# A change to a kernel

A Trainium2 kernel in Tile for eight cores. Each change is traced through the code before it is run; then its result is given, and at the end why.

## The inputs

From the reference program:

~~~python
D_MODEL = 1024
BATCH = 1
SEQ = 1024
DEPTH = 1
CHUNK = 64
EPS = 1e-6
GDN_HEADS = 4
GDN_DK = 128
GDN_DV = 128
GDN_CONV = 4
ATT_HEADS = 8
ATT_DH = 64
ATT_BAND = 9
REL_CLIP = 128
D_FF = 2816
FFN_CONV = 3
KEY_A = GDN_HEADS * GDN_DK
VAL_A = GDN_HEADS * GDN_DV
WIDTH_B = ATT_HEADS * ATT_DH
IN_SIZES = (KEY_A, KEY_A, VAL_A, VAL_A, GDN_HEADS, GDN_HEADS,
            WIDTH_B, WIDTH_B, WIDTH_B, D_MODEL, D_MODEL)
IN_SPLITS = tuple(sum(IN_SIZES[:i + 1]) for i in range(len(IN_SIZES) - 1))
D_IN = sum(IN_SIZES)
CONV_A = 2 * KEY_A + VAL_A
kernel_name = "hybrid_gdn_bandattn_convffn"
_drawn_inputs = setup_float32
def setup_float32(seed: int = 0) -> dict:
    key = jax.random.key(0)
    ks = jax.random.split(key, 20)
    f32 = jnp.float32
    nrm = lambda k, shape, s: jax.random.normal(k, shape, f32) * s
    gain = lambda k, shape: 1.0 + 0.02 * jax.random.normal(k, shape, f32)
    dt = jnp.exp(jax.random.uniform(ks[4], (DEPTH, GDN_HEADS), f32, np.log(1e-3), np.log(1e-1)))
    return {
        "x": nrm(ks[0], (BATCH, SEQ, D_MODEL), 1.0),
        "norm_mix_w": gain(ks[1], (DEPTH, D_MODEL)),
        "w_in": nrm(ks[2], (DEPTH, D_MODEL, D_IN), D_MODEL ** -0.5),
        "conv_qkv_w": nrm(ks[3], (DEPTH, GDN_CONV, CONV_A), GDN_CONV ** -0.5),
        "a_log": jnp.log(jax.random.uniform(ks[5], (DEPTH, GDN_HEADS), f32, 1.0, 16.0)),
        "dt_bias": dt + jnp.log(-jnp.expm1(-dt)),
        "gdn_norm_w": gain(ks[6], (DEPTH, GDN_DV)),
        "w_branch_a": nrm(ks[7], (DEPTH, VAL_A, D_MODEL), VAL_A ** -0.5),
        "w_branch_b": nrm(ks[8], (DEPTH, WIDTH_B, D_MODEL), WIDTH_B ** -0.5),
        "rel_bias": nrm(ks[9], (DEPTH, ATT_HEADS, 2 * REL_CLIP + 1), 0.5),
        "w_out": nrm(ks[10], (DEPTH, D_MODEL, D_MODEL), D_MODEL ** -0.5),
        "norm_ffn_w": gain(ks[11], (DEPTH, D_MODEL)),
        "w_up": nrm(ks[12], (DEPTH, D_MODEL, 2 * D_FF), D_MODEL ** -0.5),
        "conv_ffn_w": nrm(ks[13], (DEPTH, FFN_CONV, 2 * D_FF), FFN_CONV ** -0.5),
        "conv_ffn_b": nrm(ks[14], (DEPTH, 2 * D_FF), 0.02),
        "w_down": nrm(ks[15], (DEPTH, D_FF, D_MODEL), D_FF ** -0.5),
        "norm_final_w": gain(ks[16], (D_MODEL,)),
    }
def setup_float32(seed=0):
    import zlib
    import numpy as np
    out = dict(_drawn_inputs(seed))
    spreads = {}
    factors = {'norm_mix_w': 4.481,
     'gdn_norm_w': 7.719,
     'norm_ffn_w': 13.458,
     'conv_ffn_b': 13.927,
     'norm_final_w': 8.202,
     'rel_bias': 3.069}
    for name, (base, spread) in spreads.items():
        noise = np.random.default_rng([zlib.crc32(name.encode()), seed]).standard_normal(out[name].shape)
        drawn = base * np.exp(spread * noise) if base else spread * noise
        out[name] = __import__('jax').numpy.asarray(drawn.astype(out[name].dtype))
    for name, factor in factors.items():
        out[name] = (out[name] * factor).astype(out[name].dtype)
    return out
def setup_inputs():
    return {k: jnp.asarray(v).astype(jnp.bfloat16) for k, v in setup_float32(0).items()}
~~~

## The kernel

This version passes the check below.

~~~python
import numpy as np
import ml_dtypes
import concourse.bass as bass
from concourse import mybir
BF = mybir.dt.bfloat16
F32 = mybir.dt.float32
ACT = mybir.ActivationFunctionType
ALU = mybir.AluOpType
AX = mybir.AxisListType
GROUPS = [list(range(8))]
EPS = 1e-6
def input_shard_spec():
    return {}
def _constants():
    i = np.arange(128)
    a, b = i[:, None], i[None, :]
    mats = [
        a == b,
        a + b == 127,
        a <= b,
        a > b,
        np.ones((128, 128)),
        (a > b) & (a // 8 == b // 8),
        (a < b) & (a // 8 == b // 8),
    ]
    for s in (8, 16, 32, 64):
        mats.append(((b // s) % 2 == 1) & (a // s == b // s - 1))
    far = np.zeros((128, 384))
    far[0, :] = 1
    far[1, :64] = 1
    cm = np.zeros((128, 128))
    cm[1, 64:] = -30000.0
    neg = -1e30
    mats += [np.where((a > b) & (a // 8 == b // 8), 0, neg), np.where(a <= b, 0, neg), -1.0 * (a <= b)]
    mats += [far, cm]
    return np.concatenate([np.asarray(m, np.float32) for m in mats], axis=1).astype(ml_dtypes.bfloat16)
def kernel(tc, ins, outs):
    nc = tc.nc
    out = outs[0]
    pid = nc.partition_id()
    half = pid % 2
    head = pid // 2
    hoff = half * 512
    consts_np = _constants()
    cdram = nc.inline_tensor(consts_np, name="cmats")
    sel_np = np.zeros((8, 128, 2), np.float32)
    for r in range(8):
        sel_np[r, :, 0] = r % 2
        sel_np[r, :, 1] = r // 2
    seld = nc.inline_tensor(sel_np, name="coresel")
    scratch = nc.dram_tensor("relscratch", [1, 385], BF)
    from contextlib import ExitStack
    with ExitStack() as es:
        cp = es.enter_context(tc.sbuf_pool(name="cp", bufs=1))
        wp = es.enter_context(tc.sbuf_pool(name="wp", bufs=1))
        ps = es.enter_context(tc.psum_pool(name="ps", bufs=1))
        def T(pool, shape, dt, name, **kw):
            return pool.tile(shape, dt, name=name, **kw)
        def gps(shape=(128, 512), dt=F32):
            return ps.tile(list(shape), dt, name="gmm", tag="g", bufs=2)
        def fps(shape=(128, 512), dt=F32):
            return ps.tile(list(shape), dt, name="fmm", tag="f", bufs=1)
        def mps(shape=(128, 512), dt=F32):
            return ps.tile(list(shape), dt, name="pmm", tag="m", bufs=2)
        def dps(shape=(128, 512), dt=F32):
            return ps.tile(list(shape), dt, name="dmm", tag="d", bufs=2)
        def aps(shape=(128, 512), dt=F32):
            return ps.tile(list(shape), dt, name="amm", tag="a", bufs=1)
        def mm(o, l, r, start, stop):
            return nc.tensor.matmul(o, lhsT=l, rhs=r, start=start, stop=stop, skip_group_check=True)
        def after(later, earlier):
            tc.add_manual_dep(later.ins, earlier.ins.name, mybir.DependencyInfo(mybir.DependencyClass.NoSync, mybir.DependencyReason.DATA), reason="issue order")
        def a2a(dst, src, pattern, stream, rep=False):
            with tc.collective(replica_groups=GROUPS, shared_outs=[dst], sems=1, stream=stream) as cc:
                (r,) = cc.sems
                kw = dict(repeat=pattern) if rep else dict(rearrange=pattern)
                inc = cc.remote_dma_broadcast_einops(dst, src, remote_sem=r, **kw)
                cc.wait_inc(r, inc, acquire=[dst])
        nc.scalar.preload_act_table_set("exp_and_others")
        idt = T(cp, [128, 128], BF, "idt")
        ident = idt[:]
        CM = T(cp, [128, consts_np.shape[1] - 128], BF, "cmat")
        anti = CM[:, 0:128]
        mI = CM[:, 128:256]
        mS = CM[:, 256:384]
        ones = CM[:, 384:512]
        bd = CM[:, 512:640]
        bdT = CM[:, 640:768]
        levT = [CM[:, 768 + 128 * i:896 + 128 * i] for i in range(4)]
        ngA = CM[:, 1280:1408]
        ngT = CM[:, 1408:1536]
        nmI = CM[:, 1536:1664]
        far = CM[:, 1664:2048]
        cmb = T(cp, [128, 128], BF, "cmb")
        early = tc.sbuf_pool(name="early", bufs=1)
        ep = early.__enter__()
        xt = T(ep, [128, 1024], BF, "xt")
        xin = ins["x"][0]
        w_in = ins["w_in"][0].rearrange("(k p) c -> p k c", p=128)
        WGm = [T(ep, [128, 8, 128], BF, f"WG{m}") for m in range(4)]
        WAv = T(ep, [128, 8, 72], BF, "WAv")
        vecA = T(cp, [8, 128], BF, "vecA")
        vecB = T(cp, [12, 128], BF, "vecB")
        vecC = T(cp, [1, 128], BF, "vecC")
        vecF = T(cp, [64, 128], BF, "vecF")
        sel = T(cp, [128, 2], F32, "sel")
        hsc = T(cp, [128, 2], BF, "hsc")
        gate_dma = []
        def sdma(out, in_):
            d = nc.sync.dma_start(out=out, in_=in_)
            if gate_dma:
                after(d, gate_dma[0])
            return d
        def load_wg(m, base):
            return sdma(WGm[m][:], w_in[:, :, bass.ds(base + head * 128, 128)])
        sdma(xt[:], xin[bass.ds(pid * 128, 128), :])
        sdma(idt[:], cdram[:, 0:128])
        sdma(vecA[:], ins["norm_mix_w"][0].rearrange("(k p) -> k p", p=128))
        load_wg(1, 512)
        sdma(WAv[:, :, 64:72], w_in[:, :, 2048:2056])
        sdma(WAv[:, :, 0:64], w_in[:, :, bass.ds(2056 + 1024 + pid * 64, 64)])
        for m in (1, 0, 2):
            sdma(vecB[4 * m:4 + 4 * m, :], ins["conv_qkv_w"][0][:, bass.ds(m * 512 + head * 128, 128)])
        sdma(CM[:, 0:512], cdram[:, 128:640])
        sdma(CM[:, 1280:1664], cdram[:, 1408:1792])
        sdma(hsc[:, 0:1], ins["a_log"][0:1, bass.ds(head, 1)].to_broadcast([128, 1]))
        sdma(hsc[:, 1:2], ins["dt_bias"][0:1, bass.ds(head, 1)].to_broadcast([128, 1]))
        sdma(sel[:], seld[bass.ds(pid, 1), :, :].rearrange("o p c -> (o p) c"))
        sdma(vecC[:], ins["gdn_norm_w"][0:1, :])
        nexp = T(cp, [128, 1], F32, "nexp")
        nc.vector.memset(nexp[:], -0.5)
        apc = tc.sbuf_pool(name="ap", bufs=1, side="right")
        apool = apc.__enter__()
        gpc = tc.sbuf_pool(name="gp", bufs=1, side="right")
        gp = gpc.__enter__()
        warm = T(cp, [128, 512], BF, "warm")
        nc.vector.memset(warm[:], 0.0)
        Sg = T(gp, [128, 256], BF, "Sg0")
        nc.vector.memset(Sg[:, 0:128], 0.0)
        qT = T(apool, [128, 1024], BF, "qT")
        kT = T(apool, [128, 1024], BF, "kT")
        vx = T(apool, [128, 8, 128], BF, "vx")
        nc.vector.memset(qT[64:128, :], 0.0)
        nc.vector.memset(kT[64:128, :], 0.0)
        wps = fps()
        for i in range(9):
            mm(wps[:], warm[:, 0:128], warm[:], True, True)
        vcA = T(cp, [128, 8], F32, "vcA")
        vps = dps((128, 8), BF)
        nc.tensor.transpose(vps[:], vecA[:], ident[0:8, 0:8])
        nc.vector.tensor_copy(out=vcA[:], in_=vps[:])
        hTa = [T(ep, [128, 8, 4, 128], BF, f"hTa{q}") for q in range(2)]
        hs = [T(ep, [128, 4, 128], BF, f"hs{q}") for q in range(2)]
        ssq = T(cp, [128, 4], F32, "ssq")
        sqa = T(ep, [128, 512], BF, "sqa")
        sqb = T(ep, [128, 512], BF, "sqb")
        nc.scalar.activation(out=sqa[:], in_=xt[:, 0:512], func=ACT.Square, accum_out=ssq[:, 0:1])
        nc.vector.scalar_tensor_tensor(out=sqb[:], in0=xt[:, 512:1024], scalar=1.0, in1=xt[:, 512:1024], op0=ALU.mult, op1=ALU.mult, accum_out=ssq[:, 1:2])
        nc.gpsimd.tensor_tensor(out=ssq[:, 2:3], in0=ssq[:, 0:1], in1=ssq[:, 1:2], op=ALU.add)
        nc.gpsimd.tensor_scalar(out=ssq[:, 2:3], in0=ssq[:, 2:3], scalar1=1.0 / 1024, scalar2=EPS, op0=ALU.mult, op1=ALU.add)
        nc.gpsimd.tensor_tensor(out=ssq[:, 3:4], in0=ssq[:, 2:3], in1=nexp[:], op=ALU.pow)
        xs = [T(ep, [128, 512], BF, f"xs{q}") for q in range(2)]
        for q in range(2):
            nc.vector.tensor_scalar(out=xs[q][:], in0=xt[:, q * 512:(q + 1) * 512], scalar1=ssq[:, 3:4], scalar2=None, op0=ALU.mult)
            for e in range(2):
                p = (gps if q == 0 else dps)((128, 2, 128), BF)
                for k in range(2):
                    nc.tensor.transpose(p[:, k, :], xs[q][:, (2 * e + k) * 128:(2 * e + k + 1) * 128], ident)
                for k in range(2):
                    kk = 4 * q + 2 * e + k
                    if e == 0:
                        ea0 = nc.scalar.activation(out=hs[q][:, k, :], in_=p[:, k, :], func=ACT.Copy, scale=vcA[:, kk:kk + 1])
                    else:
                        nc.vector.tensor_scalar(out=hs[q][:, 2 + k, :], in0=p[:, k, :], scalar1=vcA[:, kk:kk + 1], scalar2=None, op0=ALU.mult)
            a2a(hTa[q][:].rearrange("p r k c -> p r (k c)"), hs[q][:].rearrange("p k c -> p (k c)"), "R p f -> S p R f", f"h{q}", rep=True)
        def own(k, lo=0, n=4):
            return hTa[k // 4][:, bass.ds(half * 4 + lo, n), k % 4, :]
        nc.vector.tensor_copy(out=WGm[0][0:1, 0, 0:1], in_=hs[1][0:1, 3, 0:1])
        gate_dma.append(load_wg(0, 0))
        load_wg(2, 1024)
        WA = T(ep, [128, 8, 128], BF, "WA")
        for m in range(2):
            sdma(WA[:, :, m * 64:(m + 1) * 64], w_in[:, :, bass.ds(2056 + m * 512 + pid * 64, 64)])
        sdma(CM[:, 512:1280], cdram[:, 640:1408])
        sdma(CM[:, 1664:], cdram[:, 1792:])
        rel = ins["rel_bias"][0]
        sdma(scratch[:, 0:257], rel[bass.ds(pid, 1), :])
        sdma(scratch[:, 257:385].rearrange("o (a b) -> (o a) b", b=1), rel[bass.ds(pid, 1), 256:257].to_broadcast([128, 1]))
        sdma(cmb[:], cdram[:, consts_np.shape[1] - 128:])
        load_wg(3, 1536)
        BT4 = T(cp, [128, 128], BF, "BT4")
        BT3 = T(cp, [128, 128], BF, "BT3")
        def toep(o):
            v = scratch[0:1, o:o + 128]
            return bass.AP(tensor=v.tensor, offset=v.offset, ap=[[1, 128], [1, 128]])
        sdma(BT4[:], toep(1))
        sdma(BT3[:], toep(129))
        sdma(cmb[0:1, :], scratch[0:1, 257:385])
        btm = nc.gpsimd.memset(BT4[0:64, 0:64], -30000.0)
        Wg = T(ep, [128, 8, 256], BF, "Wg")
        for m in range(2):
            sdma(Wg[:, :, m * 128:(m + 1) * 128], w_in[:, :, bass.ds(3592 + m * 1024 + pid * 128, 128)])
        xown = T(wp, [128, 1024], BF, "xown")
        for h in range(2):
            sdma(xown[h * 64:(h + 1) * 64, :], xin[bass.ds(h * 512 + pid * 64, 64), :])
        wbB = T(wp, [128, 4, 1024], BF, "wbB")
        sdma(wbB[:], ins["w_branch_b"][0].rearrange("(k p) c -> p k c", p=128))
        wbA = T(wp, [128, 4, 1024], BF, "wbA")
        sdma(wbA[:], ins["w_branch_a"][0].rearrange("(k p) c -> p k c", p=128))
        wo = T(wp, [128, 8, 1024], BF, "wo")
        sdma(wo[:], ins["w_out"][0].rearrange("(k p) c -> p k c", p=128))
        fr = pid * 352
        wu = T(wp, [128, 8, 704], BF, "wu")
        w_up = ins["w_up"][0].rearrange("(k p) c -> p k c", p=128)
        for g in range(2):
            sdma(wu[:, :, g * 352:(g + 1) * 352], w_up[:, :, bass.ds(g * 2816 + fr, 352)])
        wfin = T(wp, [128, 1024], BF, "wfin")
        sdma(wfin[:], ins["norm_final_w"][:].unsqueeze(0).to_broadcast([128, 1024]))
        nc.vector.memset(vecF[:], 0.0)
        sdma(vecF[32:40, :], ins["norm_ffn_w"][0].rearrange("(k p) -> k p", p=128))
        for g in range(2):
            for j in range(3):
                n = 128 if j < 2 else 96
                r0 = (g * 3 + j) * 4
                sdma(vecF[r0:r0 + 3, 0:n], ins["conv_ffn_w"][0][:, bass.ds(g * 2816 + fr + j * 128, n)])
                sdma(vecF[r0 + 3:r0 + 4, 0:n], ins["conv_ffn_b"][0:1, bass.ds(g * 2816 + fr + j * 128, n)])
        wpt = fps()
        for i in range(10):
            wl = mm(wpt[:], hs[1][:, 0, :], warm[:], True, True)
        nc.vector.memset(vx[:], 0.0)
        vcB = T(cp, [128, 12], F32, "vcB")
        vps = dps((128, 12), BF)
        nc.tensor.transpose(vps[:], vecB[:], ident[0:12, 0:12])
        nc.vector.tensor_copy(out=vcB[:], in_=vps[:])
        dg = [T(cp, [128, 4, 128], BF, f"dg{m}") for m in range(3)]
        for m in (1, 0, 2):
            for i in range(4):
                nc.gpsimd.tensor_scalar(out=dg[m][:, i, :], in0=ident, scalar1=vcB[:, 4 * m + i:4 * m + i + 1], scalar2=1.0, op0=ALU.mult, op1=ALU.mult)
        pk = gps()
        for k in range(8):
            m_ = mm(pk[:].rearrange("p (a b) -> p a b", a=4), WGm[1][:, k, :], own(k), k == 0, k == 7)
            if k == 3:
                for i in range(7):
                    after(mm(wpt[:].rearrange("p (a b) -> p a b", a=4), warm[:, 0:128], hTa[0][:, 0:4, 0, :], True, True), m_)
        pk3 = gps((128, 4))
        for k in range(8):
            mm(pk3[:, 0:3], WGm[1][:, k, :], hTa[k // 4][:, 3, k % 4, 125:128], k == 0, k == 7)
        ab8 = T(gp, [128, 8, 8], F32, "ab")
        for hf in range(2):
            pv = mps((128, 4, 72))
            for c in range(4):
                for k in range(8):
                    m_ = mm(pv[:, c, :], hTa[k // 4][:, hf * 4 + c, k % 4, :], WAv[:, k, :], k == 0, k == 7)
                    if hf == 1 and k == 0 and c == 0:
                        pv1 = m_
            nc.vector.tensor_copy(out=ab8[:, hf * 4:hf * 4 + 4, :], in_=pv[:, :, 64:72])
            nc.vector.tensor_copy(out=vx[:, hf * 4:hf * 4 + 4, bass.ds(half * 64, 64)], in_=pv[:, :, 0:64])
        ea = T(gp, [128, 1], F32, "ea")
        after(nc.scalar.activation(out=ea[:], in_=hsc[:, 0:1], func=ACT.Exp), ea0)
        y = T(gp, [128, 4], F32, "y")
        nc.vector.tensor_tensor(out=y[:], in0=ab8[:, bass.ds(half * 4, 4), bass.ds(head + 4, 1)].squeeze(2), in1=hsc[:, 1:2].to_broadcast([128, 4]), op=ALU.add)
        ny = T(gp, [128, 4], F32, "ny")
        nc.vector.scalar_tensor_tensor(out=ny[:], in0=y[:], scalar=-1.0, in1=y[:], op0=ALU.mult, op1=ALU.min)
        e0 = T(gp, [128, 4], F32, "e0")
        nc.scalar.activation(out=e0[:], in_=ny[:], func=ACT.Exp)
        e1 = T(gp, [128, 4], F32, "e1")
        e1i = nc.scalar.activation(out=e1[:], in_=e0[:], func=ACT.Ln, bias=1.0)
        g = T(gp, [128, 4], F32, "g")
        g0 = nc.vector.scalar_tensor_tensor(out=g[:], in0=y[:], scalar=0.0, in1=e1[:], op0=ALU.max, op1=ALU.add)
        nc.vector.tensor_scalar(out=g[:], in0=g[:], scalar1=ea[:, 0:1], scalar2=-1.0, op0=ALU.mult, op1=ALU.mult)
        eb = T(gp, [128, 4], F32, "eb")
        nc.scalar.activation(out=eb[:], in_=ab8[:, bass.ds(half * 4, 4), bass.ds(head, 1)].squeeze(2), func=ACT.Exp, scale=-1.0)
        nbeta = T(gp, [128, 4], F32, "nbeta")
        nc.vector.tensor_scalar(out=nbeta[:], in0=eb[:], scalar1=-1.0, scalar2=-1.0, op0=ALU.mult, op1=ALU.add)
        nc.vector.reciprocal(out=nbeta[:], in_=nbeta[:])
        gsb = T(gp, [128, 2, 4], BF, "gsb")
        nc.vector.tensor_copy(out=gsb[:, 0, :], in_=g[:])
        gsl = nc.vector.tensor_tensor(out=gsb[:, 1, :], in0=g[:], in1=gsb[:, 0, :], op=ALU.subtract)
        pre = [T(gp, [128, 516], BF, f"pre{m}") for m in range(3)]
        sil = [T(gp, [128, 512], BF, f"sil{m}") for m in range(3)]
        qn = T(gp, [128, 512], BF, "qn")
        kn = T(gp, [128, 512], BF, "kn")
        def proj(m, pf=gps, p=None, p3=None):
            f_ = None
            if p is None:
                p = pf()
                for k in range(8):
                    m_ = mm(p[:].rearrange("p (a b) -> p a b", a=4), WGm[m][:, k, :], own(k), k == 0, k == 7)
                    f_ = f_ or m_
                p3 = pf((128, 4))
                for k in range(8):
                    mm(p3[:, 0:3], WGm[m][:, k, :], hTa[k // 4][:, 3, k % 4, 125:128], k == 0, k == 7)
            nc.scalar.copy(out=pre[m][:, 3:515], in_=p[:])
            nc.vector.tensor_scalar(out=pre[m][:, 0:3], in0=p3[:, 0:3], scalar1=sel[:, 0:1], scalar2=None, op0=ALU.mult)
            return f_
        def conv(m, pf=gps):
            p = pf()
            for j in range(4):
                m_ = mm(p[:], dg[m][:, j, :], pre[m][:, j:j + 512], j == 0, j == 3)
                if j == 0:
                    f_ = m_
            if m == 1:
                after(pv1, m_)
            th = gp.tile([128, 512], F32, name="th", tag="th", bufs=2)
            t_ = nc.scalar.activation(out=th[:], in_=p[:], func=ACT.Tanh, scale=0.5)
            nc.vector.scalar_tensor_tensor(out=sil[m][:], in0=th[:], scalar=1.0, in1=p[:], op0=ALU.add, op1=ALU.mult)
            return t_ if m == 1 else f_
        marks = {}
        def hilo(src, name, split=2):
            t = T(gp, [128, 2, 4], BF, name)
            last = nc.vector.tensor_copy(out=t[:, 0, :], in_=src)
            if split == 2:
                last = nc.vector.tensor_tensor(out=t[:, 1, :], in0=src, in1=t[:, 0, :], op=ALU.subtract)
            marks[name] = last
            return t
        def bcast(t, rhs, split=2, pf=gps):
            pe = pf((128, 4, 128))
            for c in range(4):
                for s in range(split):
                    mm(pe[:, c, :], t[:, s, c:c + 1].to_broadcast([128, 128]), rhs, s == 0, s == split - 1)
            return pe
        def tok_rsqrt(src, eps, name, pf=gps):
            sp = pf((128, 4))
            for c in range(4):
                mm(sp[:, c:c + 1], src[:, c * 128:(c + 1) * 128], ones[:, 0:1], True, True)
            r = T(gp, [128, 4], F32, name)
            nc.vector.tensor_scalar(out=r[:], in0=sp[:], scalar1=eps, scalar2=None, op0=ALU.add)
            marks[name] = nc.gpsimd.tensor_tensor(out=r[:], in0=r[:], in1=nexp[:].to_broadcast([128, 4]), op=ALU.pow)
            return r
        def l2n(m, dst, pf=gps, split=2):
            sq = gp.tile([128, 512], BF, name="sq", tag="sq", bufs=2)
            nc.vector.tensor_tensor(out=sq[:], in0=sil[m][:], in1=sil[m][:], op=ALU.mult)
            r = tok_rsqrt(sq, 4 * EPS, f"rn{m}", pf)
            pe = bcast(hilo(r[:], f"rnb{m}", split), ident, split=split, pf=pf)
            for h in range(2):
                hs = slice(h * 256, (h + 1) * 256)
                marks[f"n{m}{h}"] = nc.vector.tensor_tensor(out=dst[:, hs], in0=sil[m][:, hs], in1=pe[:, 2 * h:2 * h + 2].rearrange("p a b -> p (a b)"), op=ALU.mult)
        def b4(m):
            return m.unsqueeze(1).to_broadcast([128, 4, 128])
        def bc4(ap):
            return ap.unsqueeze(2).to_broadcast([128, 4, 128])
        proj(1, gps, pk, pk3)
        thk = conv(1)
        after(e1i, thk)
        nbs = T(gp, [128, 2, 4], BF, "nbs")
        nc.vector.tensor_copy(out=nbs[:, 0, :], in_=nbeta[:])
        nc.vector.tensor_tensor(out=nbs[:, 1, :], in0=nbeta[:], in1=nbs[:, 0, :], op=ALU.subtract)
        l2n(1, kn, fps)
        after(btm, marks["rn1"])
        after(g0, marks["rnb1"])
        after(marks["n10"], gsl)
        apl = nc.scalar.preload_act_table_set("exp_and_others")
        after(apl, e1i)
        def decay(name, cols, rows, mask):
            pe = gps((128, 4, 128))
            mm(pe[:], ident, b4(mask), True, False)
            for s in range(2):
                mm(pe[:], cols, gsb[:, s, :].unsqueeze(2).to_broadcast([128, 4, 128]), False, False)
                for c in range(4):
                    mm(pe[:, c, :], gsb[:, s, c:c + 1].to_broadcast([128, 128]), rows, False, s == 1)
            d = T(gp, [128, 4, 128], BF, name)
            after(nc.scalar.activation(out=d[:], in_=pe[:], func=ACT.Exp), apl)
            return d
        decA = decay("decA", mI, nmI, ngA)
        decT = decay("decT", nmI, mI, ngT)
        pe = bcast(nbs, ident, pf=dps)
        kb = T(gp, [128, 512], BF, "kb")
        for h in range(2):
            hs = slice(h * 256, (h + 1) * 256)
            kbi = nc.vector.tensor_tensor(out=kb[:, hs], in0=kn[:, hs], in1=pe[:, 2 * h:2 * h + 2].rearrange("p a b -> p (a b)"), op=ALU.mult)
        N1 = [T(gp, [128, 2, 128], BF, f"N1{s}") for s in range(2)]
        N1T = [T(gp, [128, 2, 128], BF, f"N1T{s}") for s in range(2)]
        AnT = T(gp, [128, 4, 128], BF, "AnT")
        p1 = gps((128, 4, 128))
        p2 = gps((128, 4, 128))
        for c in range(4):
            cs = slice(c * 128, (c + 1) * 128)
            mm(p1[:, c, :], kb[:, cs], kn[:, cs], True, True)
            nmm = mm(p2[:, c, :], kn[:, cs], kb[:, cs], True, True)
        def b2(m):
            return m.unsqueeze(1).to_broadcast([128, 2, 128])
        def tri(s, name):
            return gp.tile([128, 2, 128], BF, name=name + str(s), tag=f"tri{s}", bufs=8)
        T1s = []
        for s in range(2):
            ss = slice(2 * s, 2 * s + 2)
            nc.vector.tensor_tensor(out=N1[s][:], in0=p1[:, ss], in1=decA[:, ss], op=ALU.mult)
            nc.vector.tensor_tensor(out=AnT[:, ss], in0=p2[:, ss], in1=decT[:, ss], op=ALU.mult)
            nc.vector.tensor_tensor(out=N1T[s][:], in0=AnT[:, ss], in1=b2(bdT), op=ALU.mult)
            T1, T1T = tri(s, "T1"), tri(s, "T1T")
            nc.vector.tensor_tensor(out=T1[:], in0=N1[s][:], in1=b2(ident), op=ALU.add)
            nc.vector.tensor_tensor(out=T1T[:], in0=N1T[s][:], in1=b2(ident), op=ALU.add)
            T1s.append([T1[:], T1T[:]])
        AM = [T(gp, [128, 4, 128], BF, f"AM{i}") for i in range(4)]
        def mul(s, name, lhsT, rhs, acc=None, dst=None, on=None):
            p = (gps if name[0] != "P" else aps if s == 0 else fps)((128, 2, 128))
            on = ("A" if s == 0 else "V") if on is None else on
            pe_acc = acc is not None and on == "A"
            for c in range(2):
                if pe_acc:
                    mm(p[:, c, :], ident, acc[:, c, :], True, False)
                marks[name + str(s)] = mm(p[:, c, :], lhsT[:, c, :], rhs[:, c, :], not pe_acc, True)
            if dst is None:
                t = tri(s, name)
                dst = t[:]
            if on == "A":
                nc.scalar.copy(out=dst, in_=p[:])
            elif acc is not None:
                nc.vector.tensor_tensor(out=dst, in0=p[:], in1=acc, op=ALU.add)
            else:
                nc.vector.tensor_copy(out=dst, in_=p[:])
            return dst
        st = []
        n2 = []
        for s in range(2):
            n2.append((mul(s, "N2", N1T[s][:], N1[s][:], on="A"), mul(s, "N2T", N1[s][:], N1T[s][:], on="V" if s else "A")))
            st.append(T1s[s])
        for i in range(4):
            nc.gpsimd.tensor_tensor(out=AM[i][:], in0=AnT[:], in1=b4(levT[i]), op=ALU.mult)
        n4 = []
        for s in range(2):
            n4.append(mul(s, "N4T", n2[s][0], n2[s][1]))
            a, b = st[s]
            st[s] = [mul(s, "T2", n2[s][1], a, acc=a), mul(s, "T2T", a, n2[s][1], acc=b, on="V")]
        for s in range(2):
            a, b = st[s]
            st[s] = [mul(s, "T4", n4[s], a, acc=a), mul(s, "T4T", a, n4[s], acc=b, on="A" if s else "V")]
        TnT = T(gp, [128, 4, 128], BF, "Tfin")
        for li in range(4):
            pm = []
            for s in range(2):
                pm.append(mul(s, f"P{li}", AM[li][:, 2 * s:2 * s + 2], st[s][0]))
            for s in range(2):
                a, b = st[s]
                na = mul(s, f"Ta{li}", b, pm[s], acc=a) if li < 3 else None
                nb_ = mul(s, f"TaT{li}", pm[s], b, acc=b, on="A" if s else "V", dst=None if li < 3 else TnT[:, 2 * s:2 * s + 2])
                st[s] = [na, nb_]
        after(proj(0, dps), nmm)
        proj(2, dps)
        after(conv(0, dps), marks["N2T1"])
        after(conv(2, dps), marks["T2T1"])
        dcp = dps((128, 3, 4))
        for idx, w in enumerate((mI, mS, ones)):
            for s in range(2):
                mm(dcp[:, idx, :], w, gsb[:, s, :], s == 0, s == 1)
        dcol = T(gp, [128, 3, 4], F32, "dcol")
        nc.scalar.activation(out=dcol[:], in_=dcp[:], func=ACT.Exp)
        bcol = T(gp, [128, 2, 4], F32, "bcol")
        nc.vector.scalar_tensor_tensor(out=bcol[:, 0, :], in0=nbeta[:], scalar=-1.0, in1=dcol[:, 0, :], op0=ALU.mult, op1=ALU.mult)
        nc.vector.tensor_scalar(out=bcol[:, 1, :], in0=nbeta[:], scalar1=-0.5, scalar2=None, op0=ALU.mult)
        pe = bcast(gsb, mI, pf=dps)
        gamB = T(gp, [128, 512], BF, "gamB")
        nc.scalar.activation(out=gamB[:], in_=pe[:].rearrange("p a b -> p (a b)"), func=ACT.Exp)
        kt = dps((128, 4, 128), BF)
        for c in range(4):
            nc.tensor.transpose(kt[:, c, :], kn[:, c * 128:(c + 1) * 128], ident)
        kbg = T(gp, [128, 4, 128], BF, "kbg")
        kd = T(gp, [128, 4, 128], BF, "kd")
        vb = T(gp, [128, 4, 128], BF, "vb")
        nc.vector.tensor_tensor(out=kbg[:], in0=kt[:], in1=bc4(bcol[:, 0, :]), op=ALU.mult)
        nc.vector.tensor_tensor(out=kd[:], in0=kt[:], in1=bc4(dcol[:, 1, :]), op=ALU.mult)
        vt = dps((128, 4, 128), BF)
        for c in range(4):
            nc.tensor.transpose(vt[:, c, :], sil[2][:, c * 128:(c + 1) * 128], ident)
        nc.vector.tensor_tensor(out=vb[:], in0=vt[:], in1=bc4(bcol[:, 1, :]), op=ALU.mult)
        l2n(0, qn, dps, split=1)
        PT = T(gp, [128, 4, 128], BF, "PT")
        p = dps((128, 4, 128))
        for c in range(4):
            mm(p[:, c, :], kn[:, c * 128:(c + 1) * 128], qn[:, c * 128:(c + 1) * 128], True, True)
        nc.vector.tensor_tensor(out=PT[:], in0=p[:], in1=decT[:], op=ALU.mult)
        qg = T(gp, [128, 512], BF, "qg")
        nc.vector.tensor_tensor(out=qg[:], in0=qn[:], in1=gamB[:], op=ALU.mult)
        for hf in range(2):
            p = mps()
            for k in range(8):
                m_ = mm(p[:].rearrange("p (a b) -> p a b", a=4), WA[:, k, 0:128], hTa[k // 4][:, hf * 4:hf * 4 + 4, k % 4, :], k == 0, k == 7)
                if k == 0 and hf == 1:
                    after(m_, marks["T4T1"])
            nc.scalar.mul(out=qT[0:64, hf * 512:(hf + 1) * 512], in_=p[0:64, :], mul=0.125)
            nc.scalar.copy(out=kT[0:64, hf * 512:(hf + 1) * 512], in_=p[64:128, :])
        wTn = T(gp, [128, 4, 128], BF, "wTn")
        p = gps((128, 4, 128))
        for c in range(4):
            mm(p[:, c, :], kbg[:, c, :], TnT[:, c, :], True, True)
        nc.scalar.mul(out=wTn[:], in_=p[:], mul=-1.0)
        nc.gpsimd.tensor_copy(out=Sg[:, 128:256], in_=ident)
        Ss = [Sg]
        us = []
        for c in range(4):
            p = gps((128, 256))
            mm(p[:, 0:128], TnT[:, c, :], vb[:, c, :], True, False)
            mm(p[:, 0:128], wTn[:, c, :], Ss[c][:, 0:128], False, True)
            mm(p[:, 128:256], wTn[:, c, :], Ss[c][:, 128:256], True, True)
            u = T(gp, [128, 256], BF, f"u{c}")
            nc.scalar.copy(out=u[:], in_=p[:])
            us.append(u)
            d = gps((128, 256))
            mm(d[:], kd[:, c, :], u[:], True, True)
            Sn = T(gp, [128, 256], BF, f"Sg{c+1}")
            nc.vector.scalar_tensor_tensor(out=Sn[:], in0=Ss[c][:], scalar=dcol[:, 2, c:c + 1], in1=d[:], op0=ALU.mult, op1=ALU.add)
            Ss.append(Sn)
        vcC = T(cp, [128, 1], F32, "vcC")
        vps = fps((128, 1), BF)
        nc.tensor.transpose(vps[:], vecC[:], ident[0:1, 0:1])
        nc.vector.tensor_copy(out=vcC[:], in_=vps[:])
        p = fps()
        for k in range(8):
            mm(p[:].rearrange("p (a b) -> p a b", a=4), WGm[3][:, k, :], own(k), k == 0, k == 7)
        zs = T(gp, [128, 512], BF, "zs")
        th = gp.tile([128, 512], F32, name="th", tag="th", bufs=2)
        nc.scalar.activation(out=th[:], in_=p[:], func=ACT.Tanh, scale=0.5)
        nc.vector.scalar_tensor_tensor(out=zs[:], in0=th[:], scalar=1.0, in1=p[:], op0=ALU.add, op1=ALU.mult)
        nc.vector.tensor_scalar(out=zs[:], in0=zs[:], scalar1=vcC[:], scalar2=0.5 * float(np.sqrt(128.0)), op0=ALU.mult, op1=ALU.mult)
        Sall = T(gp, [128, 8, 128], BF, "Sall")
        a2a(Sall[:], Ss[4][:, 0:128], "R p f -> S p R f", "state", rep=True)
        oH = T(gp, [128, 512], BF, "oH")
        ph = gps()
        for c in range(4):
            cs = slice(c * 128, (c + 1) * 128)
            mm(ph[:, cs], Ss[c][:, 128:256], qg[:, cs], True, False)
            mm(ph[:, cs], us[c][:, 128:256], PT[:, c, :], False, True)
        nc.scalar.copy(out=oH[:], in_=ph[:])
        Sin = T(gp, [128, 128], BF, "Sin")
        sini = nc.vector.tensor_scalar(out=Sin[:], in0=Sall[:, bass.ds(head * 2, 1), :].squeeze(1), scalar1=sel[:, 0:1], scalar2=None, op0=ALU.mult)
        oT = gps()
        for c in range(4):
            cs = slice(c * 128, (c + 1) * 128)
            mm(oT[:, cs], Ss[c][:, 0:128], qg[:, cs], True, False)
            mm(oT[:, cs], us[c][:, 0:128], PT[:, c, :], False, False)
            oTl = mm(oT[:, cs], Sin[:], oH[:, cs], False, True)
        sqo = T(gp, [128, 512], BF, "sqo")
        sqi = nc.scalar.activation(out=sqo[:], in_=oT[:], func=ACT.Square)
        oz = T(gp, [128, 512], F32, "oz")
        ozi = nc.vector.tensor_tensor(out=oz[:], in0=oT[:], in1=zs[:], op=ALU.mult)
        ro = tok_rsqrt(sqo, 16384 * EPS, "ro")
        pe = bcast(hilo(ro[:], "rob", 1), ident, split=1)
        oa = T(gp, [128, 512], BF, "oa")
        oai = nc.vector.tensor_tensor(out=oa[:], in0=oz[:], in1=pe[:].rearrange("p a b -> p (a b)"), op=ALU.mult)
        oar = T(apool, [128, 8, 64], BF, "oar")
        a2a(oar[:], oa[:].rearrange("p (s c) -> p s c", s=8), "R p S f -> S p R f", "oa")
        gts = [T(apool, [128, 8, 2, 64], BF, f"gts{i}") for i in range(2)]
        grx = [T(apool, [128, 8, 2, 64], BF, f"grx{i}") for i in range(2)]
        def gate(gi, hf):
            p = fps()
            for k in range(8):
                m_ = mm(p[:].rearrange("p (a b) -> p a b", a=4), Wg[:, k, gi * 128:(gi + 1) * 128], hTa[k // 4][:, hf * 4:hf * 4 + 4, k % 4, :], k == 0, k == 7)
                if k == 0 and gi > 0:
                    after(m_, oTl)
            nc.scalar.activation(out=gts[gi][:, :, hf, :], in_=p[:].rearrange("p (s c) -> p s c", s=8), func=ACT.Tanh, scale=0.5)
        obT = T(apool, [128, 1024], BF, "obT")
        nms = []
        TS = 4
        for t in range(8):
            nb = min(t, 4) + 1
            b0 = 5 - nb
            qs = qT[:, t * 128:(t + 1) * 128]
            nm = apool.tile([128, 3], F32, name="nm", tag="nm", bufs=3)
            rs = apool.tile([128, 3], F32, name="rs", tag="rs", bufs=3)
            Pb = apool.tile([128, 640], BF, name="Pb", tag="Pb", bufs=2)
            dd = dps((128, 2, 128))
            po = dd[:, 1, :]
            parts = [(slice(512, 640), None)]
            if nb > 1:
                S = mps()
                kx = t - 4 + b0
                mm(S[:, b0 * 128:512], qs, kT[:, kx * 128:t * 128], True, False)
                if b0 < 3:
                    mm(S[:, b0 * 128:384], cmb[:], far[:, b0 * 128:384], False, False)
                mm(S[:, 384:512], BT3[:], anti, False, True)
                parts.append((slice(b0 * 128, 512), S))
            Sd = dd[:, 0, :]
            m_ = mm(Sd, qs, kT[:, t * 128:(t + 1) * 128], True, False)
            if t == TS:
                after(m_, oTl)
            mm(Sd, BT4[:], anti, False, True)
            srcs = [Sd] + ([S[:, b0 * 128:512]] if nb > 1 else [])
            for i, (sl, _) in enumerate(parts):
                nms.append(nc.vector.tensor_reduce(out=nm[:, i:i + 1], in_=srcs[i], axis=AX.X, op=ALU.max, negate=True))
            if nb > 1:
                nc.vector.tensor_tensor(out=nm[:, 2:3], in0=nm[:, 0:1], in1=nm[:, 1:2], op=ALU.min)
            if t == TS:
                after(nms[-1], sini)
                after(nms[-2], sini)
            mx = nm[:, 2:3] if nb > 1 else nm[:, 0:1]
            for i, (sl, _) in enumerate(parts):
                e_ = nc.scalar.activation(out=Pb[:, sl], in_=srcs[i], func=ACT.Exp, bias=mx, accum_out=rs[:, i:i + 1])
                if t == TS:
                    after(e_, sqi)
            rr = apool.tile([128, 1], F32, name="rr", tag="rr", bufs=3)
            if nb > 1:
                nc.vector.tensor_tensor(out=rs[:, 2:3], in0=rs[:, 0:1], in1=rs[:, 1:2], op=ALU.add)
            nc.vector.reciprocal(out=rr[:], in_=rs[:, 2:3] if nb > 1 else rs[:, 0:1])
            Pn = apool.tile([128, 640], BF, name="Pn", tag="Pn", bufs=2)
            v_ = nc.vector.tensor_scalar(out=Pn[:, b0 * 128:640], in0=Pb[:, b0 * 128:640], scalar1=rr[:], scalar2=None, op0=ALU.mult)
            if t == TS - 1:
                after(v_, sini)
            tp = aps((128, 640), BF)
            for b in range(b0, 5):
                nc.tensor.transpose(tp[:, b * 128:(b + 1) * 128], Pn[:, b * 128:(b + 1) * 128], ident)
            PTs = apool.tile([128, 640], BF, name="PTs", tag="PTs", bufs=2)
            nc.vector.tensor_copy(out=PTs[:, b0 * 128:640], in_=tp[:, b0 * 128:640])
            for b in range(b0, 5):
                mm(po, vx[:, t - 4 + b, :], PTs[:, b * 128:(b + 1) * 128], b == b0, b == 4)
            nc.scalar.copy(out=obT[:, t * 128:(t + 1) * 128], in_=po)
        obr = T(apool, [128, 8, 2, 64], BF, "obr")
        a2a(obr[:], obT[:].rearrange("p (h s c) -> p h s c", h=2, s=8), "R p h S c -> S p R h c", "ob")
        t1s = []
        oa4 = oar[:].rearrange("p (j two) c -> p j (two c)", two=2)
        for gi in range(2):
            for hf in range(2):
                gate(gi, hf)
            a2a(grx[gi][:].rearrange("p r h c -> p r (h c)"), gts[gi][:].rearrange("p s h c -> p s (h c)"), "R p S f -> S p R f", f"gates{gi}")
        for q in range(2):
            pa = gps((128, 4, 128))
            for ct in range(4):
                col = (q * 4 + ct) * 128
                for j in range(4):
                    mm(pa[:, ct, :], wbA[:, j, col:col + 128], oa4[:, j, :], j == 0, j == 3)
            ga = grx[0][:, q * 4:q * 4 + 4].rearrange("p r h c -> p r (h c)")
            t1 = T(apool, [128, 4, 128], F32, f"t1{q}")
            nc.vector.scalar_tensor_tensor(out=t1[:], in0=ga, scalar=1.0, in1=pa[:], op0=ALU.add, op1=ALU.mult)
            t1s.append(t1)
        vc = T(cp, [128, 64], F32, "vc")
        vps = fps((128, 64), BF)
        nc.tensor.transpose(vps[:], vecF[:], ident[0:64, 0:64])
        nc.vector.tensor_copy(out=vc[:], in_=vps[:])
        early.__exit__(None, None, None)
        wdp = es.enter_context(tc.sbuf_pool(name="wdp", bufs=1, reuse_waits="tile"))
        wd = [T(wdp, [128, 8, 1024], BF, f"wd{j}") for j in range(3)]
        gpc.__exit__(None, None, None)
        mp = es.enter_context(tc.sbuf_pool(name="mp", bufs=1, reuse_waits="tile"))
        obs = T(mp, [128, 4, 128], BF, "obs")
        ob2 = obr[:].rearrange("p (j two) h c -> p j two (h c)", two=2)
        nc.vector.tensor_tensor(out=obs[:], in0=ob2[:, :, 0, :], in1=ob2[:, :, 1, :], op=ALU.add)
        mixT = [T(mp, [128, 4, 128], BF, f"mixT{q}") for q in range(2)]
        for q in range(2):
            pb = mps((128, 4, 128))
            for ct in range(4):
                col = (q * 4 + ct) * 128
                for j in range(4):
                    mm(pb[:, ct, :], wbB[:, j, col:col + 128], obs[:, j, :], j == 0, j == 3)
            gb = grx[1][:, q * 4:q * 4 + 4].rearrange("p r h c -> p r (h c)")
            t2 = mp.tile([128, 4, 128], F32, name="t2", tag="t2", bufs=2)
            nc.vector.scalar_tensor_tensor(out=t2[:], in0=gb, scalar=1.0, in1=pb[:], op0=ALU.add, op1=ALU.mult)
            nc.vector.tensor_tensor(out=mixT[q][:], in0=t1s[q][:], in1=t2[:], op=ALU.add)
        x1 = T(mp, [128, 1024], F32, "x1")
        ss2 = T(mp, [128, 8], F32, "ss2")
        junk = T(mp, [128, 1024], BF, "junk")
        px = [dps(), dps()]
        for q in range(2):
            for n in range(2):
                for k in range(4):
                    mm(px[n][:], mixT[q][:, k, :], wo[:, q * 4 + k, n * 512:(n + 1) * 512], q == 0 and k == 0, q == 1 and k == 3)
        for n in range(2):
            sl = slice(n * 512, (n + 1) * 512)
            nc.vector.scalar_tensor_tensor(out=x1[:, sl], in0=px[n][:], scalar=0.5, in1=xown[:, sl], op0=ALU.mult, op1=ALU.add)
            nc.scalar.activation(out=junk[:, sl], in_=x1[:, sl], func=ACT.Square, accum_out=ss2[:, n:n + 1])
        def rstd2(o, a, b):
            nc.gpsimd.tensor_tensor(out=o, in0=a, in1=b, op=ALU.add)
            nc.gpsimd.tensor_scalar(out=o, in0=o, scalar1=1.0 / 1024, scalar2=EPS, op0=ALU.mult, op1=ALU.add)
            nc.gpsimd.tensor_tensor(out=o, in0=o, in1=nexp[:], op=ALU.pow)
        rstd2(ss2[:, 2:3], ss2[:, 0:1], ss2[:, 1:2])
        h2 = [T(mp, [128, 512], BF, f"h2{n}") for n in range(2)]
        hp = aps((128, 8, 128), BF)
        for n in range(2):
            sl = slice(n * 512, (n + 1) * 512)
            nc.vector.tensor_scalar(out=h2[n][:], in0=x1[:, sl], scalar1=ss2[:, 2:3], scalar2=None, op0=ALU.mult)
            for k in range(4):
                nc.tensor.transpose(hp[:, n * 4 + k, :], h2[n][:, k * 128:(k + 1) * 128], ident)
        h2t = [T(mp, [128, 8, 64], BF, f"h2t{h}") for h in range(2)]
        apc.__exit__(None, None, None)
        late = es.enter_context(tc.sbuf_pool(name="late", bufs=1, side="right", reuse_waits="tile"))
        h2a = [late.tile([128, 8, 8, 64], BF, name=f"h2a{h}", tag=f"big{h}", bufs=1) for h in range(2)]
        for h in range(2):
            nc.vector.tensor_tensor(out=h2t[h][:], in0=hp[:, :, h * 64:(h + 1) * 64], in1=vc[:, 32:40].unsqueeze(2).to_broadcast([128, 8, 64]), op=ALU.mult)
            a2a(h2a[h][:].rearrange("p r k c -> p r (k c)"), h2t[h][:].rearrange("p k c -> p (k c)"), "R p f -> S p R f", f"h2{h}", rep=True)
        w_down = ins["w_down"][0].rearrange("(r q) c -> q r c", q=352)
        for j in range(3):
            n = 128 if j < 2 else 96
            for rr in range(0, 8, 4):
                nc.gpsimd.tensor_copy(out=wd[j][0:1, rr:rr + 1, 0:1], in_=h2a[1][0:1, 0:1, 0, 0:1])
                nc.sync.dma_start(out=wd[j][0:n, rr:rr + 4], in_=w_down[j * 128:j * 128 + n, rr:rr + 4])
        ub = [[T(late, [128, 1026], BF, f"ub{g}{j}") for j in range(3)] for g in range(2)]
        for g in range(2):
            for j in range(3):
                nc.gpsimd.memset(ub[g][j][:, 0:2], 0.0)
        act = [T(late, [128, 1024], BF, f"act{j}") for j in range(3)]
        arx = [T(late, [128, 8, 2, 64], BF, f"arx{j}") for j in range(3)]
        def up_tile(h, j):
            n = 128 if j < 2 else 96
            cv = []
            o = h * 512
            for g in range(2):
                u = ub[g][j]
                base = (g * 3 + j) * 4
                p = (gps if g == 0 else dps)()
                for k in range(8):
                    mm(p[0:n, :], wu[:, k, g * 352 + j * 128:g * 352 + j * 128 + n], h2a[h][:, :, k, :], k == 0, k == 7)
                nc.scalar.copy(out=u[0:n, 2 + o:2 + o + 512], in_=p[0:n, :])
                a = late.tile([128, 512], BF, name="cva", tag=f"cva{g}", bufs=2)
                b = late.tile([128, 512], BF, name="cvb", tag="cvb", bufs=2)
                c = late.tile([128, 512], BF, name="cvc", tag="cvc", bufs=2)
                nc.vector.tensor_scalar(out=a[0:n], in0=u[0:n, 2 + o:514 + o], scalar1=vc[0:n, base + 2:base + 3], scalar2=vc[0:n, base + 3:base + 4], op0=ALU.mult, op1=ALU.add)
                nc.vector.tensor_scalar(out=b[0:n], in0=u[0:n, 1 + o:513 + o], scalar1=vc[0:n, base + 1:base + 2], scalar2=None, op0=ALU.mult)
                nc.vector.tensor_scalar(out=c[0:n], in0=u[0:n, o:512 + o], scalar1=vc[0:n, base:base + 1], scalar2=None, op0=ALU.mult)
                nc.vector.tensor_tensor(out=a[0:n], in0=a[0:n], in1=b[0:n], op=ALU.add)
                nc.vector.tensor_tensor(out=a[0:n], in0=a[0:n], in1=c[0:n], op=ALU.add)
                cv.append(a)
            th = late.tile([128, 512], BF, name="tg", tag="tg", bufs=2)
            nc.scalar.activation(out=th[0:n], in_=cv[0][0:n], func=ACT.Tanh, scale=0.5)
            sg = late.tile([128, 512], BF, name="sgt", tag="sgt", bufs=2)
            nc.vector.scalar_tensor_tensor(out=sg[0:n], in0=th[0:n], scalar=1.0, in1=cv[0][0:n], op0=ALU.add, op1=ALU.mult)
            nc.vector.scalar_tensor_tensor(out=act[j][0:n, o:o + 512], in0=sg[0:n], scalar=0.5, in1=cv[1][0:n], op0=ALU.mult, op1=ALU.mult)
        PD = [mps(), mps()]
        def down_tile(j):
            n = 128 if j < 2 else 96
            for nn in range(2):
                for r in range(8):
                    mm(PD[nn][:], arx[j][0:n, r].rearrange("p h c -> p (h c)"), wd[j][0:n, r, nn * 512:(nn + 1) * 512], j == 0 and r == 0, j == 2 and r == 7)
        for j in range(3):
            up_tile(0, j)
        for j in range(3):
            n = 128 if j < 2 else 96
            up_tile(1, j)
            a2a(arx[j][0:n], act[j][0:n, :].rearrange("p (h s c) -> p h s c", h=2, s=8), "R p h S c -> S p R h c", f"act{j}")
        for j in range(3):
            down_tile(j)
        x3 = T(late, [128, 1024], F32, "x3")
        ss3 = T(late, [128, 8], F32, "ss3")
        for n in range(2):
            sl = slice(n * 512, (n + 1) * 512)
            nc.vector.tensor_tensor(out=x3[:, sl], in0=PD[n][:], in1=x1[:, sl], op=ALU.add)
            nc.scalar.activation(out=junk[:, sl], in_=x3[:, sl], func=ACT.Square, accum_out=ss3[:, n:n + 1])
        rstd2(ss3[:, 2:3], ss3[:, 0:1], ss3[:, 1:2])
        xo = [T(late, [128, 512], BF, f"xo{n}") for n in range(2)]
        xall = [late.tile([128, 8, 512], BF, name=f"xall{n}", tag=f"big{n}", bufs=1) for n in range(2)]
        ov = out[0].rearrange("(h r c) d -> h c r d", h=2, r=8)
        for n in range(2):
            sl = slice(n * 512, (n + 1) * 512)
            nc.vector.scalar_tensor_tensor(out=xo[n][:], in0=x3[:, sl], scalar=ss3[:, 2:3], in1=wfin[:, sl], op0=ALU.mult, op1=ALU.mult)
            a2a(xall[n][:], xo[n][:], "R p f -> S p R f", f"fin{n}", rep=True)
            for h in range(2):
                nc.sync.dma_start(out=ov[h, :, :, sl], in_=xall[n][h * 64:(h + 1) * 64])
~~~

## The check

Each version is built for the chip and then run in the instruction-level simulator with its race detector on. The run must end, and the outputs must be finite and agree with the reference within bounds. A version can fail by a data race, a semaphore race, a deadlock, NaN or inf, wrong values, a read of memory that it has not written, or a refusal by the build. The simulator fills memory that was never written with NaN and refuses most reads of bytes that still belong to an earlier tile. Tile gives a tile its slot at its first write; tiles of one tag take their slots in the order in which the code first writes them, while other ready work may be reordered; a deadlock over slots is found when the kernel is built.

## Change 1, to the kernel above

~~~diff
--- before.py
+++ after.py
@@ -545,10 +545,18 @@
             p = fps()
             for k in range(8):
                 m_ = mm(p[:].rearrange("p (a b) -> p a b", a=4), Wg[:, k, gi * 128:(gi + 1) * 128], hTa[k // 4][:, hf * 4:hf * 4 + 4, k % 4, :], k == 0, k == 7)
-                if k == 0 and gi > 0:
-                    after(m_, oTl)
+                if k == 0:
+                    f_ = m_
+                    if gi > 0:
+                        after(m_, oTl)
             nc.scalar.activation(out=gts[gi][:, :, hf, :], in_=p[:].rearrange("p (s c) -> p s c", s=8), func=ACT.Tanh, scale=0.5)
+            return f_
         obT = T(apool, [128, 1024], BF, "obT")
+        obr = []
+        obh = T(apool, [128, 2, 4, 64], BF, "obh")
+        def obsum(h):
+            o2 = obr[h][:].rearrange("p (j two) c -> p j two c", two=2)
+            return nc.vector.tensor_tensor(out=obh[:, h], in0=o2[:, :, 0, :], in1=o2[:, :, 1, :], op=ALU.add)
         nms = []
         TS = 4
         for t in range(8):
@@ -578,7 +586,10 @@
             for i, (sl, _) in enumerate(parts):
                 nms.append(nc.vector.tensor_reduce(out=nm[:, i:i + 1], in_=srcs[i], axis=AX.X, op=ALU.max, negate=True))
             if nb > 1:
-                nc.vector.tensor_tensor(out=nm[:, 2:3], in0=nm[:, 0:1], in1=nm[:, 1:2], op=ALU.min)
+                v_ = nc.vector.tensor_tensor(out=nm[:, 2:3], in0=nm[:, 0:1], in1=nm[:, 1:2], op=ALU.min)
+                if t == TS:
+                    after(marks["rob"], v_)
+                nmin = v_
             if t == TS:
                 after(nms[-1], sini)
                 after(nms[-2], sini)
@@ -603,24 +614,36 @@
             for b in range(b0, 5):
                 mm(po, vx[:, t - 4 + b, :], PTs[:, b * 128:(b + 1) * 128], b == b0, b == 4)
             nc.scalar.copy(out=obT[:, t * 128:(t + 1) * 128], in_=po)
-        obr = T(apool, [128, 8, 2, 64], BF, "obr")
-        a2a(obr[:], obT[:].rearrange("p (h s c) -> p h s c", h=2, s=8), "R p h S c -> S p R h c", "ob")
+            if t % 4 == 3:
+                ov_ = T(apool, [128, 8, 64], BF, f"obr{t // 4}")
+                a2a(ov_[:], obT[:, t // 4 * 512:t // 4 * 512 + 512].rearrange("p (s c) -> p s c", s=8), "R p S c -> S p R c", f"ob{t // 4}")
+                obr.append(ov_)
         t1s = []
         oa4 = oar[:].rearrange("p (j two) c -> p j (two c)", two=2)
         for gi in range(2):
             for hf in range(2):
-                gate(gi, hf)
+                g11 = gate(gi, hf)
             a2a(grx[gi][:].rearrange("p r h c -> p r (h c)"), gts[gi][:].rearrange("p s h c -> p s (h c)"), "R p S f -> S p R f", f"gates{gi}")
         for q in range(2):
             pa = gps((128, 4, 128))
             for ct in range(4):
                 col = (q * 4 + ct) * 128
                 for j in range(4):
-                    mm(pa[:, ct, :], wbA[:, j, col:col + 128], oa4[:, j, :], j == 0, j == 3)
+                    lastpa = mm(pa[:, ct, :], wbA[:, j, col:col + 128], oa4[:, j, :], j == 0, j == 3)
             ga = grx[0][:, q * 4:q * 4 + 4].rearrange("p r h c -> p r (h c)")
             t1 = T(apool, [128, 4, 128], F32, f"t1{q}")
             nc.vector.scalar_tensor_tensor(out=t1[:], in0=ga, scalar=1.0, in1=pa[:], op0=ALU.add, op1=ALU.mult)
             t1s.append(t1)
+        after(g11, lastpa)
+        obsum(0)
+        pbs = []
+        for q in range(2):
+            pb = mps((128, 4, 128))
+            pbs.append(pb)
+            for ct in range(4):
+                col = (q * 4 + ct) * 128
+                for j in range(4):
+                    lastpa = mm(pb[:, ct, 0:64], wbB[:, j, col:col + 128], obh[:, 0, j, :], j == 0, j == 3)
         vc = T(cp, [128, 64], F32, "vc")
         vps = fps((128, 64), BF)
         nc.tensor.transpose(vps[:], vecF[:], ident[0:64, 0:64])
@@ -630,19 +653,19 @@
         wd = [T(wdp, [128, 8, 1024], BF, f"wd{j}") for j in range(3)]
         gpc.__exit__(None, None, None)
         mp = es.enter_context(tc.sbuf_pool(name="mp", bufs=1, reuse_waits="tile"))
-        obs = T(mp, [128, 4, 128], BF, "obs")
-        ob2 = obr[:].rearrange("p (j two) h c -> p j two (h c)", two=2)
-        nc.vector.tensor_tensor(out=obs[:], in0=ob2[:, :, 0, :], in1=ob2[:, :, 1, :], op=ALU.add)
+        wpt = fps()
+        for i in range(9):
+            after(mm(wpt[:], warm[:, 0:128], warm[:], True, True), lastpa)
+        obsum(1)
         mixT = [T(mp, [128, 4, 128], BF, f"mixT{q}") for q in range(2)]
         for q in range(2):
-            pb = mps((128, 4, 128))
             for ct in range(4):
                 col = (q * 4 + ct) * 128
                 for j in range(4):
-                    mm(pb[:, ct, :], wbB[:, j, col:col + 128], obs[:, j, :], j == 0, j == 3)
+                    mm(pbs[q][:, ct, 64:128], wbB[:, j, col:col + 128], obh[:, 1, j, :], j == 0, j == 3)
             gb = grx[1][:, q * 4:q * 4 + 4].rearrange("p r h c -> p r (h c)")
             t2 = mp.tile([128, 4, 128], F32, name="t2", tag="t2", bufs=2)
-            nc.vector.scalar_tensor_tensor(out=t2[:], in0=gb, scalar=1.0, in1=pb[:], op0=ALU.add, op1=ALU.mult)
+            nc.vector.scalar_tensor_tensor(out=t2[:], in0=gb, scalar=1.0, in1=pbs[q][:], op0=ALU.add, op1=ALU.mult)
             nc.vector.tensor_tensor(out=mixT[q][:], in0=t1s[q][:], in1=t2[:], op=ALU.add)
         x1 = T(mp, [128, 1024], F32, "x1")
         ss2 = T(mp, [128, 8], F32, "ss2")
@@ -675,6 +698,9 @@
         for h in range(2):
             nc.vector.tensor_tensor(out=h2t[h][:], in0=hp[:, :, h * 64:(h + 1) * 64], in1=vc[:, 32:40].unsqueeze(2).to_broadcast([128, 8, 64]), op=ALU.mult)
             a2a(h2a[h][:].rearrange("p r k c -> p r (k c)"), h2t[h][:].rearrange("p k c -> p (k c)"), "R p f -> S p R f", f"h2{h}", rep=True)
+        wpt = fps()
+        for i in range(9):
+            mm(wpt[:], warm[:, 0:128], h2t[0][:].rearrange("p k c -> p (k c)"), True, True)
         w_down = ins["w_down"][0].rearrange("(r q) c -> q r c", q=352)
         for j in range(3):
             n = 128 if j < 2 else 96
~~~

### Trace

**Step 1. The diff, hunk by hunk.**
- `gate` returns its first matmul `f_`; no tile changes.
- `obr` becomes a list. `obh` [128,2,4,64] BF is new in `apool`. `obsum(h)` is a VectorE add.
- The `nm` min is named `v_`; at t == 4, `after(marks["rob"], v_)` is added. `nmin` is never used.
- One `ob` exchange becomes two, at t = 3 and t = 7, into `obr0` and `obr1` [128,8,64], on streams `ob0` and `ob1`.
- `g11` is the first matmul of `gate(1,1)` and is placed after the last `pa` matmul. `obsum(0)` follows. The `pb` tiles (tag `m`) move up and get columns 0:64.
- `obs` leaves `mp`. Nine idle matmuls go to a tag `f` tile. `obsum(1)` and columns 64:128 of `pbs[q]` follow.
- Nine idle matmuls read `h2t[0]` into another tag `f` tile.

**Step 2. `after(marks["rob"], v_)`: can it close a cycle?** `marks["rob"]` is the `tensor_copy` inside `hilo(ro[:], "rob", 1)`, traced before the loop; it now waits for a later-traced instruction. Both are on VectorE.

What the t = 4 min needs, by hand: nb = 5, so both reduces exist. They follow `sini`, which needs `Sall` and thus `Ss[4]`. `Sd` follows `oTl`, which needs `Sin`, `oH`, `us` and `PT`. Its `dd` takes a tag `d` slot (2 slots), the one of t = 2, freed by t = 2's `nc.scalar.copy(out=obT...)`. `S` is tag `m` (2 slots): t = 4 reuses the slot of t = 2, freed by that trip's reduce and exp. `nm` has 3 slots: t = 4 reuses t = 1's.

Trips 0 to 3 read `qT`, `kT`, `vx`, `cmb`, `BT3`, `BT4`. None needs `rob`, `pe`, `oa` or `oar`.

Tag `g` runs `ph`, `oT`, `sp`, `pe`, `pa0`, `pa1`; the attention loop takes nothing from `g`. The t = 4 exp follows `sqi`, which needs only `oT`. No path leads from `rob` back to `v_`.

**Step 3. Does the delayed `oa` exchange block the loop?** `oa` now follows t = 4's min. `ob0` needs only trips 0 to 3. If exchanges leave in written order, `ob0` waits for `oa`, which waits for t = 4's min, which needs neither. If `ob0` goes first, `oa` merely follows. Even if the wait occupied GpSimd ahead of the `ro` pow, every core sends its own `ob0` part before waiting, and that part does not need `ro`. The order is the same on all cores, so no core holds another back for ever.

**Step 4. `g11` after `lastpa`.** At that line `lastpa` is q = 1, ct = 3, j = 3 of `pa`. It needs `oar`, `wbA` and a `g` slot: `pa0` follows `sp`, `pa1` follows `pe`, freed by `oai`. Tag `f` has one slot, in order gate(0,0), (0,1), (1,0), (1,1), `vps`, `wpt`, `wpt`. Is any of these needed by `pa`? No: `t1` needs `grx[0]`, but `pa1` has its own slot and needs no `t1`. `gate(1,1)` then runs, and `gates1` after it. `f_` is set at k = 0 on every call, so it is always bound.

**Step 5. The split exchange: indices.** At t = 3, `t // 4 * 512` = 0, columns 0:512; at t = 7, 512:1024. Each is viewed `p (s c)` with s = 8, c = 64, the same form as `oa`, whose destination `oar` is also [128,8,64]. Before, core S received tokens h*512 + S*64 + c in `obr[p,R,h,c]`; now `obr[h][p,R,c]` holds the same. `obsum` adds R = 2j and 2j+1 into `obh[:, h]` [128,4,64]; all views match. The old `obs` column order was (h c), so h = 0 is 0:64 and h = 1 is 64:128, which the two matmul passes use.

**Step 6. Overlap on `obT`.** The `ob0` transfer reads columns 0:512 while trips 4 to 7 write 512:1024. The bytes are disjoint. The t = 0 to 3 copies are ordinary tracked producers of the source. The destinations are separate tiles with separate names, and these two collectives each take their own `sems=1`, so one exchange's increments do not feed the other's wait. `obsum(0)` reads a tile named in `acquire=[dst]`, as before.

**Step 7. PSUM halves of `pbs`.** The first pass writes `pb[:, ct, 0:64]` for ct = 0..3, each group four matmuls with start at j = 0. Does a later start spoil an earlier half? The Trainium skill's PSUM page says a `first_mm` matmul clears written bits over the bank, not data, and that a group is damaged only when it is still open. Every first-half group ends at j = 3 before the next is started, TensorE matmuls run in program order, and the second pass starts on other columns. For q = 0, ct = 0: 0:64 is finished, then 64:128 starts; the bits of 0:64 go clear and the sums remain. `t2` reads all 512 columns after both passes, so every one is written. The read of `pbs[q]` is the only non-TensorE access and depends on both passes.

**Step 8. Slot order for tag `m`.** S1..S7, then `pb0`, `pb1`, then `PD[0]`, `PD[1]`. `pb0` waits for S6 and `pb1` for S7. Both stay held until `t2`, with no other `m` tile written between. `obsum(1)` needs `ob1`, which needs trip 7 only, so nothing waits on a held slot.

**Step 9. Idle matmuls.** The first nine write [128,512] F32, one bank, after `lastpa`, now the last first-half `pb` matmul. That chain needs `ob0`, not tag `f`. `vps` frees the slot through its copy to `vc`. The second nine take `h2t[0]` viewed [128,512] BF, written by the VectorE multiply just above. `warm` is in `cp` and still alive. Nobody reads either tile, as with the two existing `wpt` tiles; each is released after its last matmul.

**Step 10. Space and lifetimes.** `obr` was 2048 bytes and becomes 2 × 1024. `obh` adds 1024 in `apool`, and 1024 leaves `mp`. A rough sum with `wdp` open beside `gp` is near 191 KiB, some 17 KiB under the 208 KiB usable. `obh` is last read by the second pass, traced before `apc.__exit__`; `late` uses `reuse_waits="tile"`. Delayed `g11` reads `Wg` and `hTa` in `early`, whose reuse by `wd` waits per tile. `obsum` has two SBUF inputs starting at partition 0, so no quadrant mismatch.

**Step 11. Weighing.** No fault is found. The riskiest new access is the full-width read of `pbs[q][:]` in `t2`, filled by two separated passes; it is closed by the disjoint 0:64 and 64:128 columns and by each group ending at `j == 3`. Next is the backward edge on `rob`, closed by t = 4's min needing nothing from tag `g` beyond `oT`. The residual risk is a builder limit on streams or semaphores, which the printed lines do not show. The forecast is a pass.

Verdict before the run: it passes the check (chance of passing: 86 in 100).

### Result

The version passed the check.

## Why change 1 passed

A near version deadlocked:

~~~text
concourse.bass_interp.DeadlockException: Deadlock detected!
Tile fmm_441 (needed by I-442, InstMatmult from kernel.py::70) is waiting for a slot of tag 'f' of pool 'ps' (bufs=1); all of that tag's slots are held by fmm_270.
If the tiles on a line above must be live at the same time, raise bufs= for their tag or give some of them another tag.
Core 0, ins I-238, InstMemset from kernel.py::199 deadlocked waiting for instruction I-448, InstTensorTensor from kernel.py::328 to start in instruction I-238
Core 0, ins I-408, InstTensorScalarPtr from kernel.py::269 deadlocked waiting for instruction I-451, InstTensorTensor from kernel.py::313 to start in instruction I-408
[cut]
~~~

From that version to this one:

~~~diff
--- before.py
+++ after.py
@@ -654,4 +654,5 @@
         gpc.__exit__(None, None, None)
         mp = es.enter_context(tc.sbuf_pool(name="mp", bufs=1, reuse_waits="tile"))
+        wpt = fps()
         for i in range(9):
             after(mm(wpt[:], warm[:, 0:128], warm[:], True, True), lastpa)
@@ -698,4 +699,5 @@
             nc.vector.tensor_tensor(out=h2t[h][:], in0=hp[:, :, h * 64:(h + 1) * 64], in1=vc[:, 32:40].unsqueeze(2).to_broadcast([128, 8, 64]), op=ALU.mult)
             a2a(h2a[h][:].rearrange("p r k c -> p r (k c)"), h2t[h][:].rearrange("p k c -> p (k c)"), "R p f -> S p R f", f"h2{h}", rep=True)
+        wpt = fps()
         for i in range(9):
             mm(wpt[:], warm[:, 0:128], h2t[0][:].rearrange("p k c -> p (k c)"), True, True)
~~~

The tightest place is tag `f`, with `bufs=1`. In this version the late `wpt = fps()` after `mp` is opened makes a new tile. The early `wpt` ends with the `warm` matmuls issued around `pk`, so its slot is free for the next `f` tile, the `sp` of `l2n(1, kn, fps)`. The new tile comes after `vps`, whose copy to `vc` frees the slot.

The near version lacks both new `fps()` lines, so the late bursts write the early `wpt`. That tile then stays held until matmuls placed after `lastpa`, which need the whole chain starting at `l2n`, and `l2n` needs the slot. The message says it: `fmm_441` waits for tag 'f', "all of that tag's slots are held by fmm_270". By the code `fmm_270` is the early `wpt`, the `f` tile written just before, and `fmm_441` is that `sp`, whose matmul I-442 shortly precedes I-448. I-238 waiting on I-448 fits `after(btm, marks["rn1"])`, and I-408 waiting on I-451 fits `after(g0, marks["rnb1"])`.

The rule comes from code and message: a tile holds its slot until its last access, even through a reused Python name. By the code, the first new line alone breaks the cycle, since no `f` tile lies between the two bursts (not run). The deadlock arises in the build.

On a chip. No chip run of this version is shown, and a pass in the simulator leaves that open.

The trace in hindsight. The forecast was right. Step 9 decided the real risk: it has `vps` freeing the slot through its copy and each burst tile released after its last matmul. It did not name the danger of the name `wpt` still bound to the early tile; step 11 ranked the `t2` read as riskiest instead. Step 9 is false in "the two existing `wpt` tiles": the kernel before the change has one `wps` and one `wpt`. It is also false in "That chain needs `ob0`, not tag `f`": `ob0` needs trips 0 to 3, these read `BT4`, and its memset `btm` follows `rn1`, whose `sp` is an `f` tile; the chain needs no `f` tile from `vps` onward, and that is what keeps it open. Step 8 is false in "which needs trip 7 only": `ob1` sends columns 512:1024 and needs trips 4 to 7, none of which waits for `pb0` or `pb1`. Step 3 rested on guesses about exchange order and a wait that "occupied GpSimd"; `cc.wait_inc` by default holds no engine, so that doubt closes more simply. The result settles, for the build and simulator, the backward edge on `rob` in step 2 and the stream or semaphore limit left open in step 11.

To carry over. When added matmuls write a PSUM tile through a name bound much earlier, check that the name was bound anew; otherwise the old tile holds its slot until the new last access, and a tag with `bufs=1` can close a cycle through every tile between.
